# A change to a kernel

A Trainium2 kernel in Tile. Each change is traced through the code before it is run; then its result is given, and at the end why.

## The inputs

From the reference program:

~~~python
D_MODEL = 1024
BATCH = 1
SEQ = 512
DEPTH = 1
N_META = 16
BLOCK_Q = 128
RMS_EPS = 1e-6
MLA_HEADS = 16
MLA_Q_RANK = 256
MLA_KV_RANK = 128
MLA_NOPE_DIM = 64
MLA_ROPE_DIM = 32
MLA_V_DIM = 64
MLA_WIDTH = MLA_HEADS * MLA_V_DIM
MLA_SCALE = 1.0 / math.sqrt(MLA_NOPE_DIM + MLA_ROPE_DIM)
ROPE_THETA = 10000.0
FOX_HEADS = 16
FOX_HEAD_DIM = 64
FOX_WIDTH = FOX_HEADS * FOX_HEAD_DIM
FOX_SCALE = 1.0 / math.sqrt(FOX_HEAD_DIM)
IN_SPLITS = (MLA_Q_RANK, MLA_KV_RANK, MLA_ROPE_DIM, MLA_WIDTH,
             FOX_WIDTH, FOX_WIDTH, FOX_WIDTH, FOX_HEADS, FOX_WIDTH,
             D_MODEL, D_MODEL)
IN_WIDTH = sum(IN_SPLITS)
kernel_name = 'hybrid_mla_fox_gated_merge'
_drawn_inputs = setup_inputs
def setup_inputs(seed: int = 0) -> dict:
    key = jax.random.key(seed)
    ks = jax.random.split(key, 13)
    f32 = jnp.float32
    def gain(k, n):
        return 1.0 + 0.1 * jax.random.normal(k, (DEPTH, n), f32)
    def dense(k, fan_in, fan_out):
        return jax.random.normal(k, (DEPTH, fan_in, fan_out), f32) * fan_in ** -0.5
    return {
        'x': jax.random.normal(ks[0], (BATCH, SEQ, D_MODEL), f32),
        'meta_tokens': jax.random.normal(ks[1], (N_META, D_MODEL), f32),
        'pre_norm_g': gain(ks[2], D_MODEL),
        'w_in': dense(ks[3], D_MODEL, IN_WIDTH),
        'fox_forget_b': jax.random.uniform(ks[4], (DEPTH, FOX_HEADS), f32, 1.0, 4.0),
        'mla_q_norm_g': gain(ks[5], MLA_Q_RANK),
        'mla_kv_norm_g': gain(ks[6], MLA_KV_RANK),
        'w_uq': dense(ks[7], MLA_Q_RANK, MLA_HEADS * (MLA_NOPE_DIM + MLA_ROPE_DIM)),
        'w_ukv': dense(ks[8], MLA_KV_RANK, MLA_HEADS * (MLA_NOPE_DIM + MLA_V_DIM)),
        'w_br_mla': dense(ks[9], MLA_WIDTH, D_MODEL),
        'w_br_fox': dense(ks[10], FOX_WIDTH, D_MODEL),
        'w_out': dense(ks[11], D_MODEL, D_MODEL),
        'post_norm_g': gain(ks[12], D_MODEL),
    }
def setup_inputs(seed=0):
    import zlib
    import numpy as np
    out = dict(_drawn_inputs(seed))
    spreads = {}
    factors = {}
    for name, (base, spread) in spreads.items():
        noise = np.random.default_rng([zlib.crc32(name.encode()), seed]).standard_normal(out[name].shape)
        drawn = base * np.exp(spread * noise) if base else spread * noise
        out[name] = __import__('jax').numpy.asarray(drawn.astype(out[name].dtype))
    for name, factor in factors.items():
        out[name] = (out[name] * factor).astype(out[name].dtype)
    return out
~~~

## The kernel

This version passes the check below. Parts that the changes do not touch are left out, as marked.

~~~python
import math
from contextlib import ExitStack, nullcontext
import numpy as np
import concourse.bass as bass
import concourse.tile as tile
from concourse import mybir
from concourse.masks import make_identity
from concourse._compat import with_exitstack
F32 = mybir.dt.float32
F32R = mybir.dt.float32r
F16 = mybir.dt.float16
BF16 = mybir.dt.bfloat16
I32 = mybir.dt.int32
# ... lines 14 to 16 left out
PSUM = bass.MemoryType.PSUM
DRAM = bass.MemoryType.DRAM
D = 1024
S = 512
META = 16
L = S + META
NH = 16
KD = D // 128
EPS = 1e-6
R_Q = 256
R_KV = 128
NOPE = 64
ROPE = 32
HD = 64
THETA = 10000.0
O_CQ, O_ZM, O_FQ, O_FK, O_FV, O_F, O_ZF, O_GA, O_GB = 0, 416, 1440, 2464, 3488, 4512, 4528, 5552, 6576
NSM = R_Q + R_KV + ROPE + NH
SC_MLA = 1.0 / math.sqrt(NOPE + ROPE)
SC_FOX = 4.0 / math.sqrt(HD)
# ... lines 36 to 38 left out
SF_STEP = 272
PN_STEP = 5
HALF = 272
# ... lines 42 to 44 left out
def f32(ap):
    return ap.bitcast(F32)
@with_exitstack
def block_kernel(ctx: ExitStack, tc: tile.TileContext, x, meta_tokens, pre_norm_g, w_in, fox_forget_b,
# ... lines 49 to 53 left out
    win = w_in[0].rearrange("(k p) f -> p k f", p=128)
    wout = w_out[0].rearrange("(k p) f -> p k f", p=128)
    wbr = [w_br_mla[0].rearrange("(k p) f -> p k f", p=128), w_br_fox[0].rearrange("(k p) f -> p k f", p=128)]
    wuq = w_uq[0].rearrange("(k p) f -> p k f", p=128)
    wukv = w_ukv[0]
    const = ctx.enter_context(tc.tile_pool(name="const", bufs=1))
    dram = ctx.enter_context(tc.tile_pool(name="dram", bufs=1, space=DRAM))
    ident = const.tile([128, 128], F32, tag="ident", name="ident")
    make_identity(nc, ident)
# ... lines 63 to 68 stand in the diff
    nc.gpsimd.memset(spread, 2.0 ** -14)
    su = const.tile([128, 16], F32, tag="su", name="su")
    padp = ctx.enter_context(tc.tile_pool(name="padp", bufs=1, side="right"))
    pad = padp.tile([128, 40], F32, tag="pad", name="pad")
    c_dram = dram.tile([NH, L], F32, tag="cdram", name="c_dram")
    qpe_dram = dram.tile([NH, 2, 2, 16, S], F32, tag="qpedram", name="qpe_dram")
    wp = ctx.enter_context(tc.tile_pool(name="wp", bufs=3))
    UP = 16
    uid = [0]
    written, sums_out = [False], []
    behind, lead, exps, held, first, halved, lowered = [], [], [], [], [], {}, {}
    def dma(out, src, start=None):
        with tc.issue_after(sums_out[0]) if written[0] and sums_out else nullcontext():
            ins = (start or nc.sync.dma_start)(out=out, in_=src)
# ... lines 83 to 85 left out
    def mm(*a, **k):
        nc.tensor.matmul(*a, **k)
    def tps(*a):
        nc.tensor.transpose(*a)
    def split_lo(eng, lo, src, hi):
        return eng.tensor_tensor(out=lo, in0=src, in1=f32(hi), op=ALU.subtract)
    loads, more = [0], [None]
    def mla_room():
        return more[0].tile([128, 640], F32, tag="wm", name=f"wraw{uid[0]}", bufs=1)
    def wload(srcs, room=None):
        uid[0] += 1
        u = uid[0]
        loads[0] += room is None
        if room is not None:
            raw = room()
        elif more[0] is not None and loads[0] % 7 > 4:
            raw = more[0].tile([128, 1024], F32, tag="wraw2", name=f"wraw{u}")
        elif cycle[0] and loads[0] % cycle[0] < 2:
            raw = f32(wp.tile([128, 1088], F32R, tag="wb", name=f"wraw{u}", bufs=2)[:, 0:1024])
        else:
            raw = wp.tile([128, 1024], F32, tag="wraw", name=f"wraw{u}")
        n = 0
        parts = []
        for src in srcs:
            dims = src.shape[1:]
            w = int(np.prod(dims))
            names = "abcd"[: len(dims)]
            pat = f"p ({' '.join(names)}) -> p {' '.join(names)}"
            rv = raw[:, n : n + w].rearrange(pat, **{c: d for c, d in zip(names, dims)})
            dma(rv, src)
# ... lines 116 to 122 stand in the diff
        return [wp.tile([128, 1088], F32R, tag=tag, name=f"{a}{u}", bufs=n)[:, up : up + 1024] for a in ("w", "wl")]
    def half_rooms(u):
        w = wp.tile([128, 1088], F32R, tag="w", name=f"w{u}", bufs=4)
        return w[:, 0:512], w[:, 512:1024]
    def wsplit(ld, up=0):
        u, raw, parts, n = ld
        if n > 512:
            wh, wl = room_of(u, up)
        else:
            wh, wl = half_rooms(u)
        with tc.issue_after(behind[0]) if behind else nullcontext(), tc.high_priority(offset=first[0]) if first else nullcontext():
            nc.scalar.copy(wh[:, :n], raw[:, :n])
        with tc.issue_after(held[0]) if held else nullcontext():
            split_lo(low[0], wl[:, :n], raw[:, :n], wh[:, :n])
# ... lines 137 to 139 left out
    def weights(srcs, wrap, up=0):
        st = {}
        def load():
            if "l" not in st:
                st["l"] = wload(srcs())
        def get():
            load()
            return wrap(wsplit(st["l"], up))
        get.load = load
        return get
    scp = ctx.enter_context(tc.tile_pool(name="scp", bufs=6))
    scale_bank, on, junk = [None], [nc.vector], []
    def scales(ws):
        st = {}
        def peak(j):
            raw = ws[j].load()[1]
            if "sc" not in st:
                st["sc"] = scp.tile([128, 16], F32, tag="sc", name=f"sc{ws[0].src and uid[0]}")
            mp = st["sc"][:, 0:2].bitcast(BF16)[:, j : j + 1]
            if on[0] is nc.scalar:
                with nc.allow_low_precision("a bound that becomes a power of two"):
                    tc.keep_in_program_order(nc.scalar.activation(junk[0], raw, AF.Abs, accum_out=mp))
            else:
                tc.keep_in_program_order(nc.vector.tensor_reduce(out=mp, in_=raw, op=ALU.max, axis=AX.X, apply_absolute_value=True))
        def run_():
            if "done" in st:
                return
            st["done"] = True
            for w in ws:
                w.peak()
            sc, n = st["sc"], len(ws)
            ps = scale_bank[0](f"scale{uid[0]}")[:, 0:n]
            mm(ps, spread, sc[:, 0:2].bitcast(BF16)[:, 0:n], start=True, stop=True)
            t, inv, r = (sc[:, o : o + n] for o in (3, 7, 11))
            with tc.high_priority(offset=200):
                nc.vector.tensor_scalar(out=t.bitcast(I32), in0=ps.bitcast(I32), scalar1=0x7F800000, scalar2=0x00800000,
                                        op0=ALU.bitwise_and, op1=ALU.bitwise_or)
                nc.vector.reciprocal(inv, t)
                nc.gpsimd.tensor_scalar(out=r, in0=t, scalar1=su[:, 5:6], scalar2=1.0, op0=ALU.mult, op1=ALU.mult)
            for j, w in enumerate(ws):
                w.s, w.r = inv[:, j : j + 1], r[:, j : j + 1]
        for j, w in enumerate(ws):
            w.scale, w.at = run_, j
            w.lift = lambda j=j: peak(j)
    class Halved:
        def __init__(self, src, room=None):
            self.src, self.room, self.ld, self.seen, self.scale, self.made = src, room, None, False, None, None
        def load(self):
            if self.ld is None:
                self.ld = wload([self.src()], self.room)
            return self.ld
        def peak(self):
            if not self.seen:
                self.seen = True
                self.lift()
        def __call__(self):
# ... lines 196 to 201 left out
            room = wp.tile([128, 1088], F32R, tag="w", name=f"w{u}", bufs=4)
            hi, lo = (room.bitcast(F16)[:, o : o + 1024] for o in (0, 1024))
# ... lines 204 to 213 left out
    def by_k(part, nk):
        h, l = (t.rearrange("p (k f) -> p k f", k=nk) for t in part)
        return (lambda k: h[:, k, :]), (lambda k: l[:, k, :])
# ... lines 217 to 230 left out
    def unit(name, getw, act, nk, sls, done, banks=None):
        st = {}
        out = []
        def prep():
            if "w" not in st:
                st["w"] = getw()
            return True
        for i, sl in enumerate(sls):
            n = sl.stop - sl.start
            for k in range(nk):
                def fn(i=i, sl=sl, k=k, n=n):
                    if "b" not in st:
                        st["b"] = prep()
                        for load in getattr(out[0][1], "nxt", ()):
                            load()
                    if k == 0:
                        st["ps"] = (banks or acc)(f"{name}{i}")
                    ps = st["ps"][:, :n]
                    (wh, wl), (ah, al) = st["w"], act(k)
                    for q, (w, a) in enumerate(((wh, ah), (wh, al), (wl, ah))):
                        mm(ps, w(k), a[:, sl], start=(k == 0 and q == 0), stop=(k == nk - 1 and q == 2))
                    if k == nk - 1:
                        done(i, ps)
                out.append((3 * n / 2.4, fn))
        out[0][1].prep = prep
        if hasattr(getw, "load"):
            out[0][1].load = getw.load
        if isinstance(getw, Halved):
            out[0][1].halved = getw
        return out
    keybank = [None]
    REAL = [slice(META, L)]
    ALLT = [slice(0, HALF), slice(HALF, L)]
    def u_act(k):
        return hTh[:, k, :], hTl[:, k, :]
    def cq_act(k):
# ... lines 267 to 272 stand in the diff
        for _, fn in steps:
            fn()
    fctx = ExitStack()
    hlp = fctx.enter_context(tc.tile_pool(name="hlp", bufs=2))
    fx = fctx.enter_context(tc.tile_pool(name="fx", bufs=1))
    KP = [fx.tile([128, L], F32R, tag=n, name=n) for n in ("KPH", "KPL")]
    nc.vector.memset(f32(KP[1]), 0.0)
    hls = {}
    def hl_done(key, n, w, getw=None):
        def done(i, ps):
            if i == 0:
                hls[key] = hlp.tile([128, 2, n], F32R, tag=f"hl{key[0]}", name="hl" + "".join(map(str, key)))
            hl = hls[key]
            o = w * i
            w_ = min(w, n - o)
            with tc.high_priority(offset=30), tc.issue_after(normed[0]) if key == ("q", 0, 0) else nullcontext():
                hi, lo = hl[:, 0, o : o + w_], hl[:, 1, o : o + w_]
                halved[key, i] = (nc.scalar.activation(hi, ps, AF.Copy, scale=getw.r) if getw else nc.scalar.copy(hi, ps)).ins
            with tc.high_priority(offset=30):
                lowered[key, i] = (nc.vector.scalar_tensor_tensor(out=lo, in0=ps, scalar=getw.r, in1=f32(hi), op0=ALU.mult,
# ... lines 293 to 303 stand in the diff
        pa1 = ph.enter_context(tc.tile_pool(name="pa1", bufs=1))
        pal = lctx.enter_context(tc.tile_pool(name="pal", bufs=1, side="right"))
        ppt = ph.enter_context(tc.tile_pool(name="ppt", bufs=2, space=PSUM))
        pps = ph.enter_context(tc.tile_pool(name="pps", bufs=2, space=PSUM, side="right"))
        warm = pa1.tile([1, 16], F32, tag="warm", name="warm")
        nc.scalar.activation(warm[:, 0:1], eps_t[0:1, 0:1], AF.Sqrt)
        hts = {}
        halves = (slice(0, 512), slice(512, D))
        def load_h(t):
            pool, tag = (wp, "wraw") if t < 3 else (pa, "ht")
            hts[t] = pool.tile([128, D], F32, tag=tag, name=f"ht{t}")
# ... lines 315 to 317 left out
            elif t < 4:
                nc.sync.dma_start(hts[t], x2[128 * t : 128 * t + 128])
            else:
                nc.sync.dma_start(hts[t][0:META], meta_tokens)
        load_h(0)
        g8 = pa1.tile([KD, 128], F32, tag="g8", name="g8")
        nc.sync.dma_start(g8, pre_norm_g[0].rearrange("(k p) -> k p", p=128))
        gcol = pa1.tile([128, KD], F32, tag="gcol", name="gcol")
# ... lines 326 to 342 left out
        gq = pa1.tile([128, R_Q + R_KV], F32, tag="gq", name="gq")
        nc.sync.dma_start(gq[:, 0:R_Q], mla_q_norm_g[0:1].broadcast_to([128, R_Q]))
        nc.sync.dma_start(gq[:, R_Q:], mla_kv_norm_g[0:1].broadcast_to([128, R_KV]))
        rt = pa1.tile([128, 5, 4, 16], F32, tag="rt", name="rt")
# ... lines 347 to 352 left out
        def rstd(dst, ss, n, epsc, rows, pin=lambda ins: ins):
# ... lines 354 to 356 left out
        hns, sts, pts0, squared = {}, {}, {}, {}
        def squares(t, pin):
            rows = 128 if t < 4 else META
            ht = hts[t]
            hn = hns[t] = pa.tile([128, D], F32, tag="hn", name=f"hn{t}", bufs=3)
            st1 = sts[t] = pa.tile([128, 16], F32, tag="st1", name=f"st1_{t}")
            if t == 0:
                for i, sl in enumerate(halves):
                    pin(nc.scalar.activation(hn[:, sl], ht[:, sl], AF.Square, accum_out=st1[:, 2 + i : 3 + i]))
                pin(nc.vector.tensor_scalar(out=st1[:, 0:1], in0=st1[:, 2:3], scalar1=1.0 / D, scalar2=EPS, op0=ALU.mult,
                                            op1=ALU.add))
                pin(nc.scalar.activation(st1[:, 1:2], st1[:, 3:4], AF.Sqrt, bias=st1[:, 0:1], scale=1.0 / D))
                pin(nc.vector.reciprocal(st1[:, 1:2], st1[:, 1:2]))
            else:
                pin(nc.scalar.activation(hn[:rows], ht[:rows], AF.Square, accum_out=st1[:rows, 0:1]))
                rstd(st1[:rows, 1:2], st1[:rows, 0:1], D, 0, rows, pin)
        def scaled(t, pin):
            rows = 128 if t < 4 else META
            for sl in halves if t == 0 else [slice(0, D)]:
                pin(nc.vector.tensor_scalar(out=hns[t][:rows, sl], in0=hts[t][:rows, sl], scalar1=sts[t][:rows, 1:2],
                                            scalar2=None, op0=ALU.mult))
        def turn(t, which=range(2)):
            rows = 128 if t < 4 else META
            for half in which:
                pt = acc(f"pt{t}_{half}").rearrange("p (a b) -> p a b", a=4) if t in (1, 4) else \
                    ppt.tile([128, 4, 128], F32, tag="pt", name=f"pt{t}_{half}")
                pts0[t, half] = pt
                for kk in range(4):
                    k = 4 * half + kk
                    tps(pt[:, kk, :rows], hns[t][:rows, 128 * k : 128 * k + 128], ident[:rows, :rows])
        def turned(t, lo, ks, pin):
# ... lines 388 to 396 stand in the diff
        def turned_all(t):
            rows, d0 = (128, META + 128 * t) if t < 4 else (META, 0)
            for half in range(2):
                um = pa.tile([128, 4, 16], F32, tag="um", name=f"um{t}_{half}")
                ks, ts = slice(4 * half, 4 * half + 4), slice(d0, d0 + rows)
                nc.vector.tensor_tensor(out=um, in0=pts0[t, half][:, :, :rows], op=ALU.mult,
# ... lines 403 to 422 stand in the diff
            if t not in psms:
                psms[t] = acc("psm4") if t == 4 else pps.tile([128, 512], F32, tag="psm", name=f"psm{t}")
            rows = 128 if t < 4 else META
            ts = slice(d0, d0 + rows)
            for k in ks:
                for q, (u, w) in enumerate(((uTh, wsh), (uTl, wsh), (uTh, wsl))):
                    if q in which:
                        mm(psms[t][:rows, q0:NSM], u[:, k, ts], w[:, k, q0:], start=(k == 0 and q == 0),
                           stop=(k == KD - 1 and q == 2))
        def back(t):
            rows, d0, q0 = (128, META + 128 * t, 0) if t < 4 else (META, 0, R_Q)
            psm = psms[t]
            sm = pa.tile([128, NSM], F32, tag="sm", name=f"sm{t}")
            st2 = pa.tile([128, 16], F32, tag="st2", name=f"st2_{t}")
# ... lines 437 to 443 stand in the diff
                for cs in range(2):
                    nc.vector.tensor_tensor(out=tm[i][:rows, cs], in0=psm[:rows, k0 + 16 * i : k0 + 16 * i + 16],
                                            in1=rt[:rows, t, 2 * i + cs], op=ALU.mult)
# ... lines 447 to 453 stand in the diff
            return sm
        def latent(t, sm):
            rows, d0, q0 = (128, META + 128 * t, 0) if t < 4 else (META, 0, R_Q)
            k0 = R_Q + R_KV
            pc = pps.tile([128, 4, 128], F32, tag="pc", name=f"pc{t}", bufs=1)
            i0 = q0 // 128
            for i in range(i0, 3):
                tps(pc[:, i, :rows], sm[:rows, 128 * i : 128 * i + 128], ident[:rows, :rows])
            tps(pc[0 : ROPE + NH, 3, :rows], sm[:rows, k0:NSM], ident[:rows, :rows])
            ds = slice(d0, d0 + rows)
            with tc.high_priority(offset=60):
                nc.scalar.copy(cTh[:, i0:3, ds], pc[:, i0:3, :rows])
                nc.scalar.copy(KP[0][0:ROPE, ds], pc[0:ROPE, 3, :rows])
                nc.scalar.activation(fT[:, ds], pc[ROPE : ROPE + NH, 3, :rows], AF.Identity, bias=fb)
                split_lo(nc.vector, cTl[:, i0:3, ds], pc[:, i0:3, :rows], cTh[:, i0:3, ds])
                split_lo(nc.vector, KP[1][0:ROPE, ds], pc[0:ROPE, 3, :rows], KP[0][0:ROPE, ds])
        order = tc.manual_schedule(engines={mybir.EngineType.PE})
        ph.enter_context(order)
        pin = tc.keep_in_program_order
        free = lambda ins: ins
        spun = acc("spun")
        for _ in range(10):
# ... lines 476 to 491 stand in the diff
        squares(1, pin)
        scaled(1, pin)
        for c in range(3):
            pin(small_hi(c, nc.gpsimd.tensor_copy))
        turned(0, 0, range(KD), pin)
        small(0, (0,), range(2))
        turn(1)
        turned(0, 1, range(KD), pin)
        pin(small_lo(0, nc.gpsimd))
        turned(1, 0, range(KD), pin)
        turned(1, 1, range(KD), pin)
        pin(small_hi(3, nc.scalar.copy))
        small(0, (1,), range(2))
        small(0, (0, 1), range(2, 6))
        small(1, (0, 1), range(6))
        small(0, (0, 1), range(6, KD))
# ... lines 508 to 515 stand in the diff
        scaled(4, pin)
        squares(3, pin)
        scaled(3, pin)
        small(0, (2,))
        sms = {0: back(0)}
        turn(2)
        turn(4)
# ... lines 523 to 566 stand in the diff
        nc.scalar.activation(fa[:, 0], fa[:, 0], AF.Exp, scale=-1.0)
# ... lines 568 to 584 stand in the diff
        with tc.issue_after(halved[("k", 1, 0), 1]):
            nc.scalar.activation(pad[0:1, 0:1], eps_t[0:1, 0:1], AF.Exp)
        nc.sync.dma_start(c_dram, fa[:, 0])
    scale_bank[0] = acc
# ... lines 589 to 604 stand in the diff
        aw = att.enter_context(tc.tile_pool(name="aw", bufs=2))
        cycle[0] = 7
        more[0] = att.enter_context(tc.tile_pool(name="wx", bufs=2))
        stp = att.enter_context(tc.tile_pool(name="stp", bufs=1, space=PSUM))
        ovp = att.enter_context(tc.tile_pool(name="ovp", bufs=1, space=PSUM))
        def bank(tag):
            return lambda name: stp.tile([128, 512], F32, tag=tag, name=name)
        def ov_bank(name):
            return ovp.tile([128, 512], F32, tag="ov", name=name)
        def two(tag):
            return lambda name: bank(tag + name[-1])(name)
        keybank[0] = lambda name: bank("b0")(name) if name[-1] == "0" else acc(name)
        cb = [[thp.tile([128, L], F32, tag="th", name=f"cb{n}{h}") for h in range(2)] for n in "pm"]
        QP = ac.tile([128, S], F32R, tag="QP", name="QP")
        maskt = ac.tile([128, L + 16], BF16, tag="maskt", name="maskt")
        junk.append(ac.tile([128, 1024], BF16, tag="junk", name="junk"))
        on[0] = nc.scalar
        nc.gpsimd.memset(maskt, 0.0)
        nc.gpsimd.affine_select(out=maskt[:, 400:L], in_=maskt[:, 400:L], pattern=[[-1, 128]], base=0,
                                channel_multiplier=1, compare_op=ALU.is_ge, fill=NEG)
        pn = [ac.tile([128, n, 2, 128], F16, tag=f"pn{g}", name=f"pn{g}") for g, n in enumerate((17, 9))]
        ptt = ac.tile([128, 18, 512], F16, tag="pt", name="pt")
# ... lines 627 to 632 left out
        gT = []
# ... lines 634 to 637 left out
        def q_mla(pr):
            ld = []
            def load():
                if not ld:
                    ld.append(wload([wuq[:, :, 192 * pr : 192 * pr + 192], wukv[:, 256 * pr : 256 * pr + 256]], mla_room))
            def get():
                load()
                u, raw, _, _ = ld[0]
# ... lines 646 to 662 left out
        def pe_unit(g):
            def room():
# ... lines 665 to 676 left out
            def half(xi, ws=None):
# ... lines 678 to 685 left out
            for xi in range(2):
                get = (lambda: half(1)) if xi else weights(srcs, lambda ws: half(0, ws))
                def done(i, ps, xi=xi):
# ... lines 689 to 692 left out
            def rest(x):
                tt, rr = room()[1], results(x)
                with nullcontext() if g else tc.issue_after(masks[0]):
                    nc.gpsimd.tensor_tensor(out=tt[:, x], in0=tt[:, x], in1=tt[:, 3 - x], op=(ALU.subtract, ALU.add)[x])
                hi, lo = rr[:, 0], rr[:, 1]
                nc.gpsimd.tensor_copy(hi.bitcast(F32R), tt[:, x])
                split_lo(nc.gpsimd, lo.bitcast(F32R), tt[:, x], hi)
# ... lines 700 to 709 left out
            return out, rest, store
        mw = {}
        def k_mla(pr):
            return unit(f"mk{pr}", lambda: by_k(mw[pr][2], 1), ckv_act, 1, ALLT, hl_done(("k", 0, pr), L, HALF), two("b"))
        vsc = {}
        def v_unit(br, pr):
            st = {}
            if br == 0:
# ... lines 718 to 724 stand in the diff
                    st["ps"] = ps
                sc = st["sc"]
                nc.vector.tensor_reduce(out=sc[:, i : i + 1], in_=ps, op=ALU.max, axis=AX.X, apply_absolute_value=True)
                if i == 0:
                    return
                nc.vector.tensor_scalar(out=sc[:, 2:3], in0=sc[:, 0:1], scalar1=sc[:, 1:2], scalar2=None, op0=ALU.max)
                nc.vector.tensor_single_scalar(out=sc[:, 2:3].bitcast(I32), in_=sc[:, 2:3].bitcast(I32),
                                               scalar=0x7F800000, op=ALU.bitwise_and)
# ... lines 733 to 739 stand in the diff
                    nc.gpsimd.tensor_scalar(out=sc[:, 4:5], in0=sc[:, 2:3], scalar1=1.0 / PSCALE, scalar2=None, op0=ALU.mult)
                lead = st["ps"][:, 0:META]
                nc.scalar.activation(vh[:, 0, 0:64].rearrange("p (r c) -> p r c", c=32)[:, :, 0:META],
                                     lead.unsqueeze(1).broadcast_to([128, 2, META]), AF.Copy, scale=sc[:, 3:4])
                parts = [(vh[:, 0, 64 : 64 + META], lead, vh[:, 0, 0:META])]
                for q, p in enumerate((st["ps"][:, META:], ps)):
                    p = p.rearrange("p (j c) -> p j c", c=128)
                    hi, lo = (vh[:, 4 * q + 1 : 4 * q + 5].rearrange("p (j l) c -> p j l c", l=2)[:, :, l] for l in range(2))
                    nc.scalar.activation(hi, p, AF.Copy, scale=sc[:, 3:4])
                    parts.append((lo, p, hi))
                for lo, p, hi in parts:
                    nc.vector.scalar_tensor_tensor(out=lo, in0=p, scalar=sc[:, 3:4], in1=hi, op0=ALU.mult, op1=ALU.subtract)
# ... lines 752 to 754 left out
            return unit(f"v{br}{pr}", get, act, nk, ALLT, done, two("c")), [(0, tr)]
        sils = {}
        def z_unit(br, pr):
            w = win_w((O_ZM, O_ZF)[br], pr)
            def done(i, pz):
                sil = aw.tile([128, S], F32, tag="sil", name=f"sil{br}{pr}")
# ... lines 761 to 768 left out
            room = ov_bank if br and not pr else None
            return unit(f"z{br}{pr}", w, u_act, KD, REAL, done, room)
        def attention(br, pr):
            scale = (SC_MLA, SC_FOX)[br]
# ... lines 773 to 775 left out
            def sets(h, b, c0, w):
                hs = slice(64 * h, 64 * h + 64)
                qs, ks = slice(128 * b, 128 * b + 128), slice(c0, c0 + w)
# ... lines 779 to 805 left out
            def scores():
# ... lines 807 to 810 left out
                for rooms, parts in (([acc, acc], ((1, 0, 272, 0), (3, 0, CUT, 272))),
# ... lines 812 to 814 left out
                    own = []
# ... lines 816 to 827 left out
            def exponentials(bs):
                with tc.high_priority(offset=60):
                    for b in bs:
                        for h in range(2):
                            sf = sf_of(h, b)
                            exps[b // 3] = nc.scalar.activation(sf, sf, AF.Exp, bias=sums["nb"][:, h, b : b + 1],
                                                                scale=-1.0, accum_out=sums["su"][:, h, b : b + 1]).ins
# ... lines 835 to 837 left out
            def norm(g):
                def fn():
                    b0, nb_ = GRP[g][0], len(GRP[g])
                    su, ri = (sums[t][:, :, b0 : b0 + nb_] for t in ("su", "ri"))
# ... lines 842 to 847 left out
                    src = sfs[g][:, :, 0 : SF_STEP * nb_].rearrange("p h (b c) -> p h b c", b=nb_)[:, :, :, 0:META]
# ... lines 849 to 851 left out
                    hi, lo, hi2 = (dst[:, :, :, 32 * i : 32 * i + META] for i in range(3))
# ... lines 853 to 855 left out
                    def parts(b, h):
                        sf = sf_of(h, b)[:, META:].rearrange("p (j c) -> p j c", c=128)
                        t0 = PN_STEP * (b % 3) + 1
                        hi, lo = (pn[g][:, t0 : t0 + 2 * b + 2, h].rearrange("p (j l) c -> p j l c", l=2)[:, :, i]
                                  for i in range(2))
                        return sf, hi, lo, sums["ri"][:, h, b : b + 1]
                    def high(b, h):
                        sf, hi, _, rib = parts(b, h)
                        normed[:] = [nc.scalar.activation(hi, sf, AF.Copy, scale=rib).ins]
                    def lower(b, h):
                        sf, hi, lo, rib = parts(b, h)
                        nc.vector.scalar_tensor_tensor(out=lo, in0=sf, scalar=rib, in1=hi, op0=ALU.mult, op1=ALU.subtract)
                    early = three_first and g == 0
# ... lines 869 to 908 left out
        def masked_bias():
            for h in range(2):
                plain, masked = cb[0][h], cb[1][h]
                with tc.issue_after(lead[0]) if lead else nullcontext():
                    nc.gpsimd.tensor_copy(masked[:, 0:META], plain[:, 0:META])
                    masks[:] = [nc.gpsimd.affine_select(out=masked[:, META:].rearrange("p (b c) -> p b c", c=128),
                                            in_=plain[:, META:].rearrange("p (b c) -> p b c", c=128),
                                            pattern=[[0, 4], [-1, 128]], base=0, channel_multiplier=1,
                                            compare_op=ALU.is_ge, fill=NEG).ins]
# ... lines 918 to 921 left out
        def feed(br, pr):
            q = (q_mla, q_fox)[br](pr)
            k = (k_mla, k_fox)[br](pr)
            v, vts[br, pr] = v_unit(br, pr)
            return q, k, v
        def ahead(steps):
            fns = [fn for _, fn in steps if hasattr(fn, "load")]
            for n, fn in enumerate(fns):
                fn.nxt = [f.load for f in fns[n + 1 : n + 4] if not hasattr(f, "halved")]
# ... lines 931 to 937 stand in the diff
        feeds = {n: feed(*stages[n]) for n in range(1, len(stages))}
        last_gates = [gate_unit() for _ in range(3)]
        tail = gate_unit()
        after = [gate_unit() for _ in range(2)]
        def halves_of(units):
            ws = [u[0][1].halved for u in units]
            scales(ws)
            return ws
        sets = [halves_of(((tail, *after) if n + 1 == len(stages) else zs[pr + 1]) if not br else feeds[n + 2] if n + 2 < len(stages) else last_gates)
                for n, (br, pr) in enumerate(stages)]
        first_z = halves_of(zs[0])
        def call(*fns):
            return [(0, fn) for fn in fns]
        def peaks(ws, engine):
            on[0] = engine
            for w in ws:
                w.peak()
        def after_keys(w, pr):
            behind[:] = [halved[("k", 0, pr), 1]]
            w()
            behind.clear()
        def loads_of(ws):
            return call(*[w.load for w in ws])
        fills, middles = [], []
        for si, (br, pr) in enumerate(stages):
            last = si + 1 == len(stages)
            ws = sets[si]
            if br == 1:
                za, zb = zs[pr]
                q, k, v = feeds[si + 1]
                fill = (vts[br, pr] if pr else begun) + za + q + zb[:3] + k + zb[3:5] + v + call(ws[0]) + zb[5:] + call(lambda ws=ws, p=stages[si + 1]: after_keys(ws[1], p[1]))
                middles.append([])
            else:
                q, k, v = last_gates if last else feeds[si + 1]
                if last:
                    fill = vts[br, pr] + q + k + v[:2] + call(ws[0].scale, ws[0]) + v[2:] + call(ws[1])
                else:
                    fill = vts[br, pr] + q + k[:KD] + v[:4] + call(ws[0].scale, ws[0]) + v[4:8] + call(lambda n=si + 1: peaks(sets[n][2:], nc.vector)) + v[8:] + call(ws[1]) + k[KD:]
                middles.append([sets[si - 1][2]])
            if br and si:
                fill += sum(map(loads_of, sets[si + 2 : si + 3]), [])
            if si == 5:
                pe, rest1, _ = pe_unit(1)
# ... lines 981 to 988 stand in the diff
        for r in (64, 32, 96):
            nc.sync.dma_start(f32(KP[0][r : r + ROPE]), f32(KP[0][0:ROPE]))
# ... lines 991 to 998 stand in the diff
        first_z[0]()
        for w in sets[0]:
            w.load()
        behind[:] = [halved[("k", 1, 0), 1]]
        run(opening[-4:])
        behind.clear()
        late = []
        for si, (br, pr) in enumerate(stages):
            last = si + 1 == len(stages)
            sc, n0, n1, va = attention(br, pr)
            fill = fills[si]
            sc()
# ... lines 1011 to 1017 stand in the diff
                low[0] = nc.vector
                for ahead_ in [fn.prep for _, fn in fill[5:] if hasattr(fn, "prep")][:2]:
                    first[:] = [60]
                    with tc.issue_after(whole[0]):
                        ahead_()
                    first.clear()
                low[0] = nc.gpsimd
                n1()
                for w in sets[0]:
                    w.peak()
                run(fill[5:9])
                for w in sets[1] + sets[2]:
                    w.load()
                run(fill[9:])
            else:
                if si == 1:
                    stores(2, 4)
                run(fill[:3])
                if si == 2:
                    stores(4, 8)
                run(fill[3:5])
# ... lines 1039 to 1081 left out
    more[0], cycle[0], on[0] = None, 0, nc.vector
    fctx.close()
    cctx.close()
    low[0] = nc.vector
    with ExitStack() as mg:
# ... lines 1087 to 1090 left out
        HK = KD // 2
# ... lines 1092 to 1110 left out
        def py(i, br):
            def get():
                return by_k(wunit([wbr[br][:, :, 128 * i : 128 * i + 128]])[0], KD)
            def done(_, ps):
# ... lines 1115 to 1122 left out
        def tsum(n, half):
            ks = slice(2 * half, 2 * half + 2)
# ... lines 1125 to 1136 left out
        lo_, up = slice(0, 256), slice(256, 512)
# ... lines 1138 to 1146 left out
        def pair_py(i, br):
# ... lines 1148 to 1154 left out
            room = []
            def take(src):
                if not room:
                    uid[0] += 1
                    hl = room_of(uid[0], UP)
# ... lines 1160 to 1225 left out
        scale_bank[0] = bank_s
# ... lines 1227 to 1230 left out
        for i in range(HK):
# ... lines 1232 to 1239 left out
            if i == 0:
                for n, (q, c) in enumerate(((0, 0), (0, 1), (1, 1), (1, 0))):
                    for half in range(2):
                        k0 = HK * q + 2 * half
# ... lines 1244 to 1249 left out
        for n, i in enumerate(PAIRED):
# ... lines 1251 to 1256 left out
            elif n >= 4:
                done = n // 2 if n < 7 else HK
# ... lines 1259 to 1286 left out
        pin = tc.keep_in_program_order
# ... lines 1288 to 1301 left out
        def squares_of(src, t, n, w=512):
# ... lines 1303 to 1306 left out
        def scaled_g(t, sl, src=None):
# ... lines 1308 to 1364 left out
    half = ROPE // 2
# ... lines 1366 to 1394 left out
~~~

## The check

Each version is built for the chip and then run in the instruction-level simulator with its race detector on. The run must end, and the outputs must be finite and agree with the reference within bounds. A version can fail by a data race, a semaphore race, a deadlock, NaN or inf, wrong values, a read of memory that it has not written, or a refusal by the build. The simulator fills memory that was never written with NaN and refuses most reads of bytes that still belong to an earlier tile. Tile gives a tile its slot at its first write; tiles of one tag take their slots in the order in which the code first writes them, while other ready work may be reordered; a deadlock over slots is found when the kernel is built.

## Change 1, to the kernel above

~~~diff
--- before.py
+++ after.py
@@ -63,6 +63,7 @@
     eps_t = const.tile([128, 32], F32, tag="eps", name="eps_t")
     nc.gpsimd.memset(eps_t[:, 0:1], EPS)
     nc.gpsimd.memset(eps_t[:, 1:2], 4.0 * EPS)
+    nc.gpsimd.memset(eps_t[:, 2:3], 0.5)
     uTh, uTl = [const.tile([128, KD, L], F32R, tag=f"token{n}", name=n) for n in ("uTh", "uTl")]
     hTh, hTl = (const.tile([128, KD, ROW16 + L - META], F16, tag=f"token{n}", name=n)[:, :, ROW16 - META :] for n in ("hTh", "hTl"))
     spread = const.tile([128, 128], BF16, tag="spread", name="spread")
@@ -116,7 +117,7 @@
             parts.append((n, w))
             n += w
         return u, raw, parts, n
-    low, rooms, cycle = [nc.gpsimd], [0], [5]
+    low, rooms, cycle = [nc.gpsimd], [0], [0]
     def room_of(u, up=0):
         rooms[0] += 1
         tag, n = ("wb", 2) if rooms[0] % 3 == 0 else ("w", 4)
@@ -267,6 +268,12 @@
         return cTh[:, k, :], cTl[:, k, :]
     def ckv_act(k):
         return cTh[:, 2, :], cTl[:, 2, :]
+    def plain_w(off, i, up=0):
+        get = weights(lambda: [win[:, :, off + 128 * i : off + 128 * i + 128]], lambda w: by_k(w[0], KD), up)
+        get.r = eps_t[:, 2:3]
+        return get
+    def both_act(k):
+        return uTh[:, k, :], uTl[:, k, :]
     def win_w(off, i, room=None):
         return Halved(lambda: win[:, :, off + 128 * i : off + 128 * i + 128], room)
     def run(steps):
@@ -293,11 +300,11 @@
                                                                   op1=ALU.subtract) if getw else split_lo(nc.vector, lo, ps, hi)).ins
         return done
     def q_fox(pr):
-        w = win_w(O_FQ, pr)
-        return unit(f"fq{pr}", w, u_act, KD, REAL, hl_done(("q", 1, pr), S, S, w))
+        w, act = (win_w(O_FQ, pr), u_act) if pr else (plain_w(O_FQ, 0), both_act)
+        return unit(f"fq{pr}", w, act, KD, REAL, hl_done(("q", 1, pr), S, S, w))
     def k_fox(pr):
-        w = win_w(O_FK, pr)
-        return unit(f"fk{pr}", w, u_act, KD, ALLT, hl_done(("k", 1, pr), L, HALF, w), keybank[0])
+        w, act = (win_w(O_FK, pr), u_act) if pr else (plain_w(O_FK, 0, UP), both_act)
+        return unit(f"fk{pr}", w, act, KD, ALLT, hl_done(("k", 1, pr), L, HALF, w), keybank[0])
     lctx = ExitStack()
     with ExitStack() as ph:
         pa = ph.enter_context(tc.tile_pool(name="pa", bufs=2))
@@ -388,9 +395,9 @@
             rows, d0 = (128, META + 128 * t) if t < 4 else (META, 0)
             for k in ks:
                 src = pts0[t, k // 4][:, k % 4, :rows]
-                hi, gk = (uTh if t < 2 else hTh)[:, k, d0 : d0 + rows], gcol[:, k : k + 1]
+                hi, gk = uTh[:, k, d0 : d0 + rows], gcol[:, k : k + 1]
                 if lo:
-                    pin(nc.vector.scalar_tensor_tensor(out=uTl[:, k, d0 : d0 + rows], in0=src, scalar=gk, in1=f32(hi) if t < 2 else hi,
+                    pin(nc.vector.scalar_tensor_tensor(out=uTl[:, k, d0 : d0 + rows], in0=src, scalar=gk, in1=f32(hi),
                                                        op0=ALU.mult, op1=ALU.subtract))
                 else:
                     pin(nc.scalar.activation(hi, src, AF.Copy, scale=gk))
@@ -403,20 +410,13 @@
                                         in1=gcol[:, ks].unsqueeze(2).broadcast_to([128, 4, rows]))
                 nc.scalar.copy(uTh[:, ks, ts], um)
                 split_lo(nc.vector, uTl[:, ks, ts], um, uTh[:, ks, ts])
-                nc.gpsimd.tensor_copy(hTh[:, ks, ts], um)
-                nc.gpsimd.tensor_tensor(out=hTl[:, ks, ts], in0=um, in1=hTh[:, ks, ts], op=ALU.subtract)
-        def widened(t, half, lo):
-            ks, ts = slice(4 * half, 4 * half + 4), slice(META + 128 * t, META + 128 * t + 128)
-            if lo:
-                nc.gpsimd.tensor_copy(hTl[:, ks, ts], f32(uTl[:, ks, ts]))
-            else:
-                nc.gpsimd.tensor_copy(uTh[:, ks, ts], hTh[:, ks, ts])
         def narrowed(t):
-            ts = slice(META + 128 * t, META + 128 * t + 128)
-            rest = pa.tile([128, D], F32, tag="hn", name=f"rest{t}", bufs=3).rearrange("p (k s) -> p k s", k=KD)
-            nc.gpsimd.tensor_copy(hTh[:, :, ts], f32(uTh[:, :, ts]))
-            nc.gpsimd.tensor_tensor(out=rest, in0=f32(uTh[:, :, ts]), in1=hTh[:, :, ts], op=ALU.subtract)
-            nc.gpsimd.tensor_tensor(out=hTl[:, :, ts], in0=rest, in1=f32(uTl[:, :, ts]), op=ALU.add)
+            n, d0 = (128, META + 128 * t) if t < 4 else (META, 0)
+            ts = slice(d0, d0 + n)
+            rest = pa.tile([128, D], F32, tag="hn", name=f"rest{t}", bufs=3)[:, 0 : KD * n].rearrange("p (k s) -> p k s", k=KD)
+            nc.scalar.activation(hTh[:, :, ts], f32(uTh[:, :, ts]), AF.Copy, scale=su[:, 2:3])
+            for out, u, op, x in ((rest, uTh, ALU.subtract, hTh[:, :, ts]), (hTl[:, :, ts], uTl, ALU.add, rest)):
+                nc.vector.scalar_tensor_tensor(out=out, in0=f32(u[:, :, ts]), scalar=su[:, 2:3], in1=x, op0=ALU.mult, op1=op)
         psms = {}
         def small(t, which, ks=range(KD)):
             d0, q0 = (META + 128 * t, 0) if t < 4 else (0, R_Q)
@@ -437,7 +437,7 @@
             k0 = R_Q + R_KV
             both = [(a, b, i) for a, b, i in ((0, R_Q, 0), (R_Q, k0, 1)) if a >= q0]
             for a, b, i in both:
-                squared[t] = nc.scalar.activation(sm[:rows, a:b], psm[:rows, a:b], AF.Square, scale=su[:rows, 3 + i : 4 + i],
+                squared[t] = nc.scalar.activation(sm[:rows, a:b], psm[:rows, a:b], AF.Square, scale=(b - a) ** -0.5,
                                                   accum_out=st2[:rows, i : i + 1]).ins
             tm = [pa.tile([128, 2, 16], F32, tag="tm", name=f"tm{t}"), psm[:, NSM : NSM + 32].rearrange("p (c f) -> p c f", c=2)]
             for i in range(2):
@@ -447,7 +447,7 @@
             nc.vector.tensor_tensor(out=sm[:rows, k0 : k0 + 32].rearrange("p (a b) -> p a b", a=2), in0=tm[0][:rows],
                                     in1=tm[1][:rows], op=ALU.add)
             rstd(st2[:rows, 2 + both[0][2] : 4], st2[:rows, both[0][2] : 2], 1, 0, rows)
-            nc.scalar.activation(sm[:rows, k0 + 32 :], psm[:rows, k0 + 32 : NSM], AF.Copy, scale=su[:rows, 1:2])
+            nc.scalar.copy(sm[:rows, k0 + 32 :], psm[:rows, k0 + 32 : NSM])
             for a, b, i in both:
                 nc.vector.scalar_tensor_tensor(out=sm[:rows, a:b], in0=psm[:rows, a:b], scalar=st2[:rows, 2 + i : 3 + i],
                                                in1=gq[:rows, a:b], op0=ALU.mult, op1=ALU.mult)
@@ -476,16 +476,15 @@
             mm(spun, KP[1][:, 0:128], KP[1][:, 0:512], start=True, stop=True)
         gps = ppt.tile([128, 4, 128], F32, tag="pt", name="gps")
         tps(gps[:, 0, 0:KD], g8, ident[0:KD, 0:KD])
+        mm(gps[:, 1, 0:1], spread[0:KD], su[0:KD, 8:9].bitcast(BF16)[:, 0:1], start=True, stop=True)
         squares(0, pin)
         scaled(0, pin)
-        mm(gps[:, 1, 0:1], spread[0:KD], su[0:KD, 8:9].bitcast(BF16)[:, 0:1], start=True, stop=True)
-        pin(nc.vector.tensor_single_scalar(out=su[:, 0:1].bitcast(I32), in_=gps[:, 1, 0:1].bitcast(I32), scalar=0x7F800000,
-                                           op=ALU.bitwise_and))
-        pin(nc.vector.tensor_scalar(out=su[:, 1:2], in0=su[:, 0:1], scalar1=2.0 ** -100, scalar2=32.0, op0=ALU.max, op1=ALU.mult))
-        pin(nc.vector.reciprocal(su[:, 2:3], su[:, 1:2]))
-        pin(nc.vector.tensor_scalar(out=gcol, in0=gps[:, 0, 0:KD], scalar1=su[:, 2:3], scalar2=None, op0=ALU.mult))
-        for c, f in ((3, R_Q ** -0.5), (4, R_KV ** -0.5), (5, 0.5)):
-            nc.gpsimd.tensor_scalar(out=su[:, c : c + 1], in0=su[:, 1:2], scalar1=f, scalar2=None, op0=ALU.mult)
+        pin(nc.vector.tensor_copy(gcol, gps[:, 0, 0:KD]))
+        nc.vector.tensor_single_scalar(out=su[:, 0:1].bitcast(I32), in_=gps[:, 1, 0:1].bitcast(I32), scalar=0x7F800000,
+                                       op=ALU.bitwise_and)
+        nc.vector.tensor_scalar(out=su[:, 1:2], in0=su[:, 0:1], scalar1=2.0 ** -100, scalar2=32.0, op0=ALU.max, op1=ALU.mult)
+        nc.vector.reciprocal(su[:, 2:3], su[:, 1:2])
+        nc.gpsimd.tensor_scalar(out=su[:, 5:6], in0=su[:, 1:2], scalar1=0.5, scalar2=None, op0=ALU.mult)
         turn(0)
         for _ in range(4):
             mm(spun, KP[1][:, 0:128], KP[1][:, 0:512], start=True, stop=True)
@@ -508,8 +507,6 @@
         small(1, (0, 1), range(6, KD))
         for c in (1, 2, 3):
             pin(small_lo(c, nc.vector))
-        nc.gpsimd.tensor_scalar(out=rt, in0=rt, scalar1=su[:, 1:2], scalar2=1.0, op0=ALU.mult, op1=ALU.mult)
-        nc.gpsimd.tensor_scalar(out=gq, in0=gq, scalar1=su[:, 1:2], scalar2=1.0, op0=ALU.mult, op1=ALU.mult)
         squares(2, pin)
         scaled(2, pin)
         squares(4, pin)
@@ -523,44 +520,29 @@
         small(1, (2,))
         turned_all(4)
         turned(2, 0, range(KD), free)
-        for half in range(2):
-            widened(2, half, 0)
         turned(2, 1, range(KD), free)
         sms[1] = back(1)
-        narrowed(0)
-        narrowed(1)
         three, first_half, second_half = (0, 1, 2), range(KD // 2), range(KD // 2, KD)
         small(4, three)
         sms[4] = back(4)
         latent(0, sms[0])
         turn(3, (0,))
         turned(3, 0, first_half, free)
-        widened(3, 0, 0)
         turned(3, 1, first_half, free)
         small(2, three, first_half)
         turn(3, (1,))
         turned(3, 0, second_half, free)
-        widened(3, 1, 0)
         turned(3, 1, second_half, free)
-        qk = q_fox(0) + k_fox(0)
-        fq_, fk_ = (fn.halved for _, fn in qk if hasattr(fn, "halved"))
-        scales([fq_, fk_])
         latent(1, sms[1])
         small(2, three, second_half)
-        scale_bank[0] = lambda name: ppt.tile([128, 4, 128], F32, tag="pt", name=name)[:, 0]
-        fq_.scale()
-        for t in (2, 3):
-            for half in range(2):
-                widened(t, half, 1)
-        behind[:] = [squared[1]]
-        qk[0][1].prep()
         sms[2] = back(2)
         small(3, three, first_half)
         latent(4, sms[4])
         small(3, three, second_half)
         sms[3] = back(3)
         latent(2, sms[2])
-        qk[8][1].prep()
+        qk = q_fox(0) + k_fox(0)
+        behind[:] = [squared[1]]
         run(qk[:7])
         latent(3, sms[3])
         nc.scalar.activation(fa[:, 0], fT, AF.Abs)
@@ -568,17 +550,9 @@
         nc.scalar.activation(fa[:, 0], fa[:, 0], AF.Ln, bias=1.0)
         nc.gpsimd.tensor_scalar(out=fa[:, 1], in0=fT, scalar1=-1.0 / SC_FOX, scalar2=0.0, op0=ALU.mult, op1=ALU.max)
         nc.vector.scalar_tensor_tensor(out=fa[:, 1], in0=fa[:, 0], scalar=1.0 / SC_FOX, in1=fa[:, 1], op0=ALU.mult, op1=ALU.add)
-        early = [win_w(O_FV, 0), win_w(O_GB, 0)]
-        scales(early)
-        for w in early:
-            w.load()
-        run(qk[7:13])
-        for w in early:
-            w.peak()
-        early[0].scale()
-        early[0]()
-        run(qk[13:])
-        early[1]()
+        for t in (4, 0, 1, 2, 3):
+            narrowed(t)
+        run(qk[7:])
         with tc.issue_after(lowered[("k", 1, 0), 1]):
             nc.vector.tensor_tensor_scan(out=fa[:, 0], data0=fa[:, 1], data1=fa[:, 2], initial=0.0, op0=ALU.add,
                                          op1=ALU.add)
@@ -589,16 +563,17 @@
     PAIRED = [i + 4 * j for i in range(4) for j in range(2)]
     gates = [(i, br) for br in (1, 0) for i in PAIRED]
     thx = [None]
-    def gate_unit(room=None, w=None):
+    def gate_unit(room=None, own=False):
         i, br = gates.pop(0)
-        w = w or win_w((O_GA, O_GB)[br], i, room)
+        off = (O_GA, O_GB)[br]
+        w, act = (plain_w(off, i), both_act) if own else (win_w(off, i, room), u_act)
         def done(_, ps):
             if len(ths) % 7 > 4:
                 ths[i, br] = thx[0].tile([128, S], F32, tag="thx", name=f"th{i}{br}")
             else:
                 ths[i, br] = thp.tile([128, L], F32, tag="th", name=f"th{i}{br}")[:, 0:S]
             nc.scalar.activation(ths[i, br], ps, AF.Tanh, scale=w.r)
-        return unit(f"pg{i}{br}", w, u_act, KD, REAL, done)
+        return unit(f"pg{i}{br}", w, act, KD, REAL, done)
     with ExitStack() as att:
         att.enter_context(tc.manual_schedule(engines={mybir.EngineType.PE}))
         ac = att.enter_context(tc.tile_pool(name="ac", bufs=1))
@@ -718,7 +693,8 @@
                 get = lambda: by_k(mw[pr][3], 1)
                 nk, act = 1, ckv_act
             else:
-                get, nk, act = early[0] if not pr else win_w(O_FV, pr), KD, u_act
+                nk = KD
+                get, act = (win_w(O_FV, pr), u_act) if pr else (plain_w(O_FV, 0, UP), both_act)
             def done(i, ps):
                 if i == 0:
                     st["sc"] = aw.tile([128, 16], F32, tag="vsc", name=f"vsc{br}{pr}", bufs=4)
@@ -733,7 +709,7 @@
                 nc.vector.tensor_scalar(out=sc[:, 2:3], in0=sc[:, 2:3], scalar1=2.0 ** -100, scalar2=2.0 ** -14,
                                         op0=ALU.max, op1=ALU.mult)
                 nc.vector.reciprocal(sc[:, 3:4], sc[:, 2:3])
-                if br:
+                if br and pr:
                     nc.gpsimd.tensor_scalar(out=sc[:, 4:5], in0=sc[:, 2:3], scalar1=get.r, scalar2=2.0 / PSCALE, op0=ALU.mult,
                                             op1=ALU.mult)
                 else:
@@ -931,7 +907,7 @@
         v, vts[1, 0] = v_unit(1, 0)
         pe0, rest0, store0 = pe_unit(0)
         pe_rest = [(0, lambda x=x: rest0(x)) for x in range(2)]
-        g = gate_unit(w=early[1])
+        g = gate_unit(own=True)
         opening = pe0 + v + [(0, in_order)] + g[:4]
         begun = g[4:]
         zs = {pr: (z_unit(1, pr), z_unit(0, pr)) for pr in range(NH // 2)}
@@ -981,8 +957,6 @@
                 fill[20:20] = pe
             fills.append(fill)
         ahead(opening + sum(fills, []) + tail)
-        for w in first_z:
-            w.load()
         run(pe0)
         sums_out[:] = bias(0)
         behind.clear()
@@ -991,8 +965,8 @@
         nc.sync.dma_start(f32(KP[1][64 : 64 + ROPE]), f32(KP[1][0:ROPE]))
         masked_bias()
         lctx.close()
-        gT += [const.tile([128, KD, S], F32, tag=f"tokenuT{n}", name=f"gT{i}") for i, n in enumerate("hl")]
         for w in first_z:
+            w.load()
             w.peak()
         run(opening[len(pe0) : -4])
         first_z[0].scale()
@@ -1011,7 +985,9 @@
             for fn in late:
                 fn()
             if si == 0:
-                run(fill[:5])
+                run(begun)
+                gT += [const.tile([128, KD, S], F32, tag=f"tokenuT{n}", name=f"gT{i}") for i, n in enumerate("hl")]
+                run(fill[4:5])
                 run(vts[1, 0] + pe_rest)
                 n0()
                 bias(1)
~~~

### Trace

1. The diff, in order.
 - `eps_t[:, 2:3]` gets 0.5 from gpsimd.
 - `cycle` starts at 0 instead of 5, so early `wload` calls never take tag `wb`.
 - New `plain_w` (a `weights` getter with `.r` = 0.5) and `both_act` (reads uTh/uTl).
 - `q_fox(0)` and `k_fox(0)` use these, and so allocate through `wsplit` and `room_of`.
 - `turned` always writes uTh. `widened` is removed. `turned_all` no longer writes hT. `narrowed` makes hTh/hTl from uT times `su[:, 2:3]`, for all five t.
 - `back` uses an immediate scale and a plain copy. gq and rt are no longer scaled by su.
 - The gps matmul moves up, `gcol` is a plain copy, and su columns 3 and 4 disappear.
 - `early` is removed. `gate_unit(own=True)` and fox v of pair 0 use `plain_w`.
 - The `first_z` loads move from before `run(pe0)` to just before the peaks. `gT` is created after `run(begun)`.

2. Scales. uT is now unscaled and hT = uT * `su[:, 2:3]`. `Halved` has `r` = t * `su[:, 5:6]` with su5 = 0.5 * su1, so a Halved product comes out at half its true value. A plain product times 0.5 is also half. q and k agree with `SC_FOX = 4.0 / math.sqrt(HD)`. For v with pr 0, `if br and pr` sends it to the `1.0 / PSCALE` branch, which suits an unscaled product; the pr > 0 branch has 2 * r, the true scale. The gate's `AF.Tanh, scale=w.r` gets 0.5. In `back`, `(b - a) ** -0.5` gives the mean square without su1. The values close.

3. gps. `tps(gps[:, 0, 0:KD]...)` is followed by `mm(gps[:, 1, 0:1]..., start=True)` in one bank. Does the start destroy the transpose? The Trainium skill's PSUM page says that `first_mm` clears written bits over the bank, not data. Nothing accumulates onto columns 0:KD afterwards. Closed. The writer of `su[0:KD, 8:9]` stands in left-out lines.

4. `narrowed`. For t = 4, n = 16 and `rest` takes 8 * 16 = 128 columns; for t = 0, 1024 columns. hTh is written by ScalarE, rest = u * su2 - hTh, hTl = uTl * su2 + rest. Columns 0:16, 16:144, ..., 400:528 cover all of L. The calls come after every `turned` and `turned_all`, and the readers through `u_act` come later. su2 is written at the `reciprocal`. Two SBUF inputs at partition 0 are legal. Closed.

5. `gT` takes tags `tokenuTh` and `tokenuTl` from `const` with bufs=1. The remaining readers of uT are fq, fk, v and the own gate; the gate's last four steps are `begun`, run just before `gT`. Every uT reader is issued by then. Closed.

6. Pool `wp`, rooms. `room_of` counts `rooms[0]` and gives `("wb", 2) if rooms[0] % 3 == 0 else ("w", 4)`, two tiles per call. A `plain_w` load has n = 8 * 128 = 1024 > 512, so each takes `room_of`.
 - fq: rooms 1, two `w`.
 - fk: rooms 2, two `w`.
 - pe0: its sources are left out. 8 heads * 32 rope columns * 2 k blocks is 512, which goes to `half_rooms` and leaves the count at 2.
 - v: rooms 3, two `wb` tiles.
 - own gate: rooms 4, two `w`.

7. Pool `wp`, raws. `loads[0]` counts `wload` calls with no room. From the printed lines: fq 1, fk 2 (cycle 0, both `wraw`). In att `cycle[0] = 7` and `more[0]` is set.
 - pe0's first step calls its own load: 3, `wraw`.
 - Its `nxt` is `fns[1:4]`, with Halved units dropped: v is 4, `wraw`; the gate is 5, 5 % 7 > 4, `wraw2`.
 - Then `for w in first_z: w.load()`: z(1,0) is 6, `wraw2`; z(0,0) is 7, and 7 % 7 = 0 < 2, so tag `wb`.
 - In the code before the change pe0 was load 7 if the same lines are counted, and v had no `room_of` tiles.

8. Order of first writes in `wb`, which has 2 slots. `w.load()` for z(0,0) comes before `run(opening[len(pe0):-4])`. v's `prep` runs only inside its first step there, since `nxt` calls `load`, not `prep`, and `run` is `fn()` per step. So the `wb` order is: z(0,0) raw, v's wh, v's wl. With cycle 0 in the earlier phase no other raw has taken `wb`. The raw takes one slot and wh the other. Can wl get a slot?

9. wl needs the release of wh or of the z(0,0) raw. wh is read by v's own matmuls up to the last k of both parts; the same matmul group at k = 0 has q = 2 with wl, so wh cannot be released first. The z(0,0) raw is held until that `Halved` is called to make its hi and lo, which happens with the z unit's prep inside `fills[0]`. Its scale `w.s` is `inv[:, j]`, made in `run_` from `mm(ps, spread, ...)`. That matmul is issued by `first_z[0].scale()`, after v's steps.

10. May PE run that scale matmul before v? `att.enter_context(tc.manual_schedule(engines={mybir.EngineType.PE}))` keeps PE in written order, so v's matmuls come first. The cycle is: v's (wl) matmul waits for wl's write, which waits for the z(0,0) raw's slot, which waits for the halving, which waits for `inv`, which waits for a matmul behind v on PE. The body of `Halved.__call__` is partly left out; its two outputs go to a `w` room, and `w.s` has no other evident consumer in the printed lines.

11. Sensitivity. Left-out lines (326 to 342, 347 to 352) might contain `wload` calls. With one more, both z raws land in `wb` and v's wh is blocked. With two, the gate raw is 7 and z(1,0) is 8, both in `wb`, ahead of v's wh; neither can be freed before v in PE order. With three or four, v's own raw is in `wb` and is needed to write wl, which again lacks a slot. Five or six extra would clear it, as would pe0 taking `room_of` (then v gets rooms 4, tag `w`). Those lines are not printed.

12. Remaining places. The `w` tag: z(1,0)'s tile follows the v and gate tiles and waits on earlier matmuls only. `eps_t` column 2 is written before its first read. SBUF growth is nil apart from tiles under existing tags.

13. Weighing. Arithmetic, narrowing and lifetimes of uT close. The fault found is the `wb` slot order: the z(0,0) raw is loaded ahead of v's wh/wl under a two-slot tag, and its release depends on PE work behind v. It holds on every schedule if the counts stand. The forecast is a slot deadlock found at the build, with the unseen load and room counts as the doubt.

Verdict before the run: it deadlocks (chance of passing: 36 in 100).

### Result

The version deadlocked.

~~~text
DeadlockException: Deadlock detected!
Tile wl4_819 (needed by I-821, InstTensorTensor from kernel.py::92) is waiting for a slot of tag 'wb' of pool 'wp' (bufs=2); all of that tag's slots are held by w4_818, wraw7_815.
Tile wraw17_1610 (needed by I-1611, InstDMACopy from kernel.py::83) is waiting for a slot of tag 'wm' of pool 'wx' (bufs=1); all of that tag's slots are held by wraw8_822.
Tile gT0_992 (needed by I-1000, InstTensorCopy from kernel.py::673) is waiting for a slot of tag 'tokenuTh' of pool 'const' (bufs=1); all of that tag's slots are held by uTh_69.
Tile gT1_993 (needed by I-1007, InstTensorCopy from kernel.py::673) is waiting for a slot of tag 'tokenuTl' of pool 'const' (bufs=1); all of that tag's slots are held by uTl_70.
If the tiles on a line above must be live at the same time, raise bufs= for their tag or give some of them another tag.
  line 1367, in kernel: with _tile.TileContext(nc) as tc:
~~~

## Trying a fix

Steps 7 to 10 already found this fault: `wl4_819` is the low half of fox v's weights, `w4_818` its high half, and `wraw7_815` the z(0,0) raw, the seventh counted load, all in two-slot `wb`. A repair must keep v's pair out of `wb`; leaving plain units uncounted also restores the former room rotation.

~~~diff
--- before.py
+++ after.py
@@ -119,15 +119,15 @@
         return u, raw, parts, n
     low, rooms, cycle = [nc.gpsimd], [0], [0]
-    def room_of(u, up=0):
-        rooms[0] += 1
-        tag, n = ("wb", 2) if rooms[0] % 3 == 0 else ("w", 4)
+    def room_of(u, up=0, plain=False):
+        rooms[0] += not plain
+        tag, n = ("wb", 2) if not plain and rooms[0] % 3 == 0 else ("w", 4)
         return [wp.tile([128, 1088], F32R, tag=tag, name=f"{a}{u}", bufs=n)[:, up : up + 1024] for a in ("w", "wl")]
     def half_rooms(u):
         w = wp.tile([128, 1088], F32R, tag="w", name=f"w{u}", bufs=4)
         return w[:, 0:512], w[:, 512:1024]
-    def wsplit(ld, up=0):
+    def wsplit(ld, up=0, plain=False):
         u, raw, parts, n = ld
         if n > 512:
-            wh, wl = room_of(u, up)
+            wh, wl = room_of(u, up, plain)
         else:
             wh, wl = half_rooms(u)
@@ -139,5 +139,5 @@
     def wunit(srcs):
         return wsplit(wload(srcs))
-    def weights(srcs, wrap, up=0):
+    def weights(srcs, wrap, up=0, plain=False):
         st = {}
         def load():
@@ -146,5 +146,5 @@
         def get():
             load()
-            return wrap(wsplit(st["l"], up))
+            return wrap(wsplit(st["l"], up, plain))
         get.load = load
         return get
@@ -270,5 +270,5 @@
         return cTh[:, 2, :], cTl[:, 2, :]
     def plain_w(off, i, up=0):
-        get = weights(lambda: [win[:, :, off + 128 * i : off + 128 * i + 128]], lambda w: by_k(w[0], KD), up)
+        get = weights(lambda: [win[:, :, off + 128 * i : off + 128 * i + 128]], lambda w: by_k(w[0], KD), up, True)
         get.r = eps_t[:, 2:3]
         return get
~~~

All four plain pairs now use the four-slot tag `w`, in the order in which PE consumes them. At the own gate, its two tiles and the halved z(1,0) tile need three slots at most. The z(0,0) raw keeps one `wb` slot without blocking v. Seven counted loads precede the `sets[0]` loads, as before the change, and later rooms keep their old numbers. No space is added. The doubt is a hidden fault in left-out lines or in the new `gT` timing. Chance of passing: 76 in 100.

The patched version passed the check.

The pass bears out the forecast: v's pair in `w` ends the hold on `wb`, and no second fault showed; the patched version was not run on a chip. The patch cures the fault. It gives up no part of the change, only v's use of `wb`, so v now shares the four `w` slots. "A repair must keep v's pair out of `wb`" is false: placing the z(0,0) raw elsewhere would also free a slot. Leaving the units uncounted was not tested alone.

## Why change 1 failed

Tiles of one tag are first written in code order, and each takes its slot then. So the build deadlocks when every slot of a tag is held by tiles whose release needs the waiting tile, or a matmul that a PE kept in order runs behind the one that needs it. Here v's high half is the first kind of holder and the z(0,0) raw the second. The check states the slot rule; `manual_schedule` in the code gives the PE order. Before the change the z loads were 5 and 6, which went to `wraw2`, and v took one `w` room.

On a chip. The build stops while the instructions are being ordered, so no program exists and nothing reaches a chip.

The trace in hindsight. The forecast was right, for the right cause: steps 6 to 10, with load 7 and room 3.

Step 12 is false in "z(1,0)'s tile follows the v and gate tiles". In the failing version v's tiles are in `wb`, and in both versions `first_z[0]()` comes before the gate's first step in `run(opening[-4:])`, so z(1,0)'s `w` room precedes the gate's.

Step 11 stands in "neither can be freed before v in PE order". The gate's raw is released by a ScalarE copy and a split that need no matmul themselves, but they write `w` tiles, and z(1,0)'s `w` room must be first written before those. That write likely needs the scale from the matmul behind v (not run).

The tile numbers in the message settle the doubts: no extra counted load, and pe0 takes no `room_of`. Step 6's pe0 size and step 10's consumer of `w.s` rested on left-out lines. The patched version passed, so the deadlock hid no second fault that the check finds.

To carry over. When a change moves loads or switches a unit to another weight path, recount the load and room counters that choose tags, list each tag's first writes in order, and check whether all of a tag's slots can be held by tiles whose release needs the waiting tile itself or work kept in order behind it.
